# A change to a kernel

A Trainium2 kernel in Tile. Each change is traced through the code before it is run; then its result is given, and at the end why.

## The inputs

From the reference program:

~~~python
D_MODEL = 1024
BATCH = 1
SEQ = 1024
DEPTH = 1
MEM_LEN = 256
N_MLSTM_HEADS = 4
MLSTM_HEAD_DIM = 128
MLSTM_WIDTH = N_MLSTM_HEADS * MLSTM_HEAD_DIM
CONV_WIDTH = 4
MLSTM_CHUNK = 128
N_DIFF_HEADS = 4
DIFF_QK_DIM = 64
DIFF_V_DIM = 2 * DIFF_QK_DIM
DIFF_WIDTH = N_DIFF_HEADS * DIFF_V_DIM
Q_BLOCK = 128
N_MEM_HEADS = 4
MEM_HEAD_DIM = 128
MEM_WIDTH = N_MEM_HEADS * MEM_HEAD_DIM
MIX_WIDTH = MLSTM_WIDTH + DIFF_WIDTH + MEM_WIDTH
IN_WIDTHS = (MLSTM_WIDTH, MLSTM_WIDTH, MLSTM_WIDTH,
             2 * N_DIFF_HEADS * DIFF_QK_DIM, 2 * N_DIFF_HEADS * DIFF_QK_DIM, DIFF_WIDTH, DIFF_WIDTH,
             MEM_WIDTH, MEM_WIDTH)
IN_WIDTH = 4608
NORM_EPS = 1e-6
_first_inputs = first_inputs
_narrow_inputs = first_inputs
CHUNK = 64
LEFT_CHUNKS = 8
BAND = (LEFT_CHUNKS + 1) * CHUNK
ATT_HEADS = 8
ATT_HEAD_DIM = 64
ATT_WIDTH = ATT_HEADS * ATT_HEAD_DIM
MAX_REL_DIST = 128
SGU_CHUNK = 128
SGU_GROUPS = 4
SGU_WIDTH = 512
SGU_GROUP_DIM = SGU_WIDTH // SGU_GROUPS
def setup_inputs(seed=0):
    out = dict(first_inputs(seed))
    for name, value in second_inputs(seed + 1).items():
        if name != "x":
            out[name + "_2"] = value
    for name, value in third_inputs(seed + 2).items():
        if name != "x":
            out[name + "_3"] = value
    return out
def setup_inputs(seed=0):
    import zlib
    import numpy as np
    out = dict(_drawn_inputs(seed))
    spreads = {}
    factors = {}
    for name, (base, spread) in spreads.items():
        noise = np.random.default_rng([zlib.crc32(name.encode()), seed]).standard_normal(out[name].shape)
        drawn = base * np.exp(spread * noise) if base else spread * noise
        out[name] = __import__('jax').numpy.asarray(drawn.astype(out[name].dtype))
    for name, factor in factors.items():
        out[name] = (out[name] * factor).astype(out[name].dtype)
    return out
~~~

## The kernel

This version passes the check below. Parts that the changes do not touch are left out, as marked.

~~~python
from contextlib import ExitStack
import numpy as np
import concourse.bass as bass
import concourse.tile as tile
from concourse import mybir
F32 = mybir.dt.float32
F32R = mybir.dt.float32r
BF = mybir.dt.bfloat16
I32 = mybir.dt.int32
AF = mybir.ActivationFunctionType
OP = mybir.AluOpType
AX = mybir.AxisListType
PSUM = bass.MemoryType.PSUM
DRAM = bass.MemoryType.DRAM
NEG = -1.0e30
EPS = 1e-6
PRIO_E = 300
LEAD = dict(norm_g=1, norm_mix_2=3, norm_ffn_2=3, norm_mix_g_3=3, norm_mlp_g_3=3)
# ... lines 19 to 25 stand in the diff
_VECS = [
    ("norm_g", 8), ("conv_b", 4), ("mnorm_g", 4), ("skip_m", 4), ("dnorm_g", 4), ("mem_norm_g", 8),
    ("final_g", 8), ("conv_w", 16), ("norm_mix_2", 8), ("b_gate_2", 16), ("norm_ffn_2", 8),
    ("norm_final_2", 8), ("norm_mix_g_3", 8), ("lru_conv_w_3", 16), ("lru_conv_b_3", 4),
    ("lru_gate_a_b_3", 4), ("lru_gate_x_b_3", 4), ("lru_a_param_3", 4), ("cc_conv_b_3", 16),
    ("cc_ln_g_3", 4), ("cc_ln_b_3", 4), ("out_norm_lru_g_3", 4), ("out_norm_cc_g_3", 4),
    ("norm_mlp_g_3", 8), ("norm_final_g_3", 8),
]
_VOFF = {}
_o = 0
for _n, _c in _VECS:
    _VOFF[_n] = (_o, _c)
    _o += _c
NV = _o
class Weights:
    def __init__(self, K, ap):
        self.K, self.ap = K, ap
        self.n = ap.shape[0]
        self.loaded = self.split = self.given = 0
        self.raw, self.parts, self.paged = {}, {}, {}
    def load_to(self, i):
        K = self.K
        while self.loaded < min(i, self.n):
            t = self.paged.pop(self.loaded, lambda: K.wr.tile([128, 1024], F32, name="wraw"))()
            K.nc.sync.dma_start(t, self.ap[self.loaded])
            self.raw[self.loaded] = t
            self.loaded += 1
    def split_to(self, i):
        K = self.K
        while self.split < min(i, self.n):
            j = self.split
            self.load_to(j + 1)
            r = self.raw.pop(j)
            s = K.ws.tile([128, 2, 1024], F32R, name="wsplit")
            K.nc.scalar.copy(s[:, 0, :], r)
            K.nc.vector.tensor_sub(s[:, 1, :], r, s[:, 0, :].bitcast(F32))
            self.parts[j] = s
            self.split += 1
            self.load_to(j + 1 + K.wr_bufs)
    def take(self, n):
        j = self.given
        self.load_to(j + 2 * n)
        self.given = self.split = j + n
        return [self.raw.pop(j + i) for i in range(n)]
    def get(self, ahead=1):
        j = self.given
        self.given += 1
        self.split_to(j + 1 + ahead)
        return self.parts.pop(j)
class Kern:
    wr_bufs = 2
    ws_bufs = 4
    pages = 28
    def __init__(self, tc, A):
        self.tc, self.nc, self.A = tc, tc.nc, A
        self.sides = []
    def spawn(self, g):
        self.sides.append(g)
        return g
    def tick(self):
        for s in list(self.sides):
            try:
                next(s)
            except StopIteration:
                self.sides.remove(s)
    def finish(self, *gs):
        while any(g in self.sides for g in gs):
            self.tick()
    def behind(self, *ins):
        es = ExitStack()
        for i in ins:
            es.enter_context(self.tc.issue_after(i.ins))
        return es
    def page(self, shape=(128, 1024), dt=F32, name="pg"):
        return self.pg.tile(list(shape), dt, name=name, tag="pg")
    def xpage(self, shape=(128, 1024), dt=F32, name="px"):
        return self.px.tile(list(shape), dt, name=name, tag="px")
    def split_page(self):
        return self.page((128, 2, 512), F32R, "sp")
    def small(self, shape, dt=F32, name="sm", bufs=None):
# ... lines 106 to 115 left out
                sc = self.sc()
                yield sc[:, :512]
                yield sc[:, 512:]
    def tp(self):
        return self.ps_tp.tile([128, 512], F32, name="tp")
    def mm3(self, ps, w, woff, wn, x, xoff, xn, first, last):
        t = self.nc.tensor
        wh, wl = w[:, 0, woff:woff + wn], w[:, 1, woff:woff + wn]
        xh, xl = x[:, 0, xoff:xoff + xn], x[:, 1, xoff:xoff + xn]
        t.matmul(ps, wh, xh, start=first, stop=False)
        t.matmul(ps, wh, xl, start=False, stop=False)
        t.matmul(ps, wl, xh, start=False, stop=last)
    def split(self, dst, off, n, src, scale=None):
        nc = self.nc
        hi, lo = dst[:, 0, off:off + n], dst[:, 1, off:off + n]
        if scale is None:
            return nc.scalar.copy(hi, src), nc.vector.tensor_sub(lo, src, hi.bitcast(F32))
        return (nc.scalar.activation(hi, src, AF.Copy, scale=scale),
                nc.vector.scalar_tensor_tensor(lo, src, scale, hi.bitcast(F32), op0=OP.mult, op1=OP.subtract))
    def split2(self, dst, off, n, src):
        hi, lo = (d[:, off:off + n] for d in dst)
        self.nc.scalar.copy(hi, src)
        self.nc.vector.tensor_sub(lo, src, hi.bitcast(F32))
    def rsqrt(self, y, v, n, parts=128):
        nc = self.nc
        t = self.nsm.tile([128, 16], F32, name="rsq_t")[:parts, :n]
        nc.vector.tensor_scalar(t.bitcast(I32), v.bitcast(I32), 1, None, op0=OP.logical_shift_right)
        nc.vector.tensor_scalar(y.bitcast(I32), t.bitcast(I32), -1.0, 1597463007.0, op0=OP.mult, op1=OP.add)
        for _ in range(3):
            nc.vector.scalar_tensor_tensor(t, y, -0.5, y, op0=OP.mult, op1=OP.mult)
            nc.vector.tensor_mul(t, t, v)
            nc.vector.scalar_tensor_tensor(y, t, 1.5, y, op0=OP.add, op1=OP.mult)
    def square_sum(self, acc, src, first, scale=1.0, eng=None):
        nc = self.nc
        eng = eng or nc.vector
        if first:
            nc.scalar.activation(acc, src, AF.Square, scale=scale)
        else:
            t = self.half_tmp("sqt")
            nc.scalar.activation(t[:, :acc.shape[-1]], src, AF.Square, scale=scale)
            eng.tensor_add(acc, acc, t[:, :acc.shape[-1]])
    def half_tmp(self, name, dt=F32, bufs=2):
        return self.tmp.tile([128, 512], dt, name=name, tag="half")
    def sums_to_cols(self, ps, off, acc, n):
        for t in range(n):
            self.nc.tensor.matmul(ps[:, off + t:off + t + 1], acc[:, t * 128:(t + 1) * 128], self.ones[:, 0:1],
                                  start=True, stop=True)
    def bcast_cols(self, cols, n):
        ps = self.tp()
        for t in range(n):
            self.row_of(ps[:, t * 128:t * 128 + 128], cols[:, t:t + 1])
        return ps
    def row_of(self, out, col):
        self.nc.tensor.transpose(out, col.to_broadcast([128, 128]), self.ident)
    def gemm_fm(self, n_units, src, evict, halves=(0, 1), N=512, lag=1, gate=None, post=None, wait=None, ahead=True,
                group=0, behind=None):
        ws = []
        if group:
            bank, late = self.banks(), []
            def ends():
                while late:
                    evict(*late.pop(0))
            for h in halves:
                for g in range(0, lag, group):
                    us = range(g, min(g + group, lag))
                    while behind is not None and len(ws) == g and g not in behind:
                        yield
                    while len(ws) < us[-1] + 1:
                        with self.behind(*(behind[g] if behind is not None else ())):
                            ws.append(self.W.get(0))
                    if ahead and h == halves[-1] and us[-1] == lag - 1:
                        self.W.split_to(self.W.given + 1)
                    pss = [next(bank) for _ in us]
                    for k in range(8):
                        while wait is not None and (k, h) not in wait:
                            yield
                        for u in us:
                            self.mm3(pss[u - g], ws[u], k * 128, 128, src(k, h), 0, N, k == 0, k == 7)
                        if k == 7:
                            ends()
# ... lines 196 to 202 stand in the diff
                    for u in us if post is not None and h == halves[-1] else ():
                        f = post(u)(u, ws[u])
                        yield
                        f()
            order = []
        else:
            order = [(u, h) for h in halves for u in range(min(lag, n_units))]
            ws = [self.W.get(0) for _ in range(lag)] if lag > 1 else []
        order += [(u, h) for u in range(lag, n_units) for h in halves]
        for i, (u, h) in enumerate(order):
            while gate is not None and not gate(u):
                yield
            if u >= len(ws):
                ws.append(self.W.get())
            elif i == lag + 1 and lag > 1 and ahead:
                self.W.split_to(self.W.given + 1)
            ps = self.mm()
            for k in range(8):
                while wait is not None and (k, h) not in wait:
                    yield
                self.mm3(ps[:, :N], ws[u], k * 128, 128, src(k, h), 0, N, k == 0, k == 7)
                if k == 3 and N == 512:
                    yield
            with self.tc.high_priority(offset=PRIO_E):
                evict(u, h, ps)
            yield
            f = post(u) if post is not None and h == 1 else None
            if f is not None:
                f = f(u, ws[u])
                yield
                f()
    def gemm_tm(self, n_pairs, src, n_tok, evict):
        for u in range(n_pairs):
            w = [self.W.get(), self.W.get()]
            for j in range(n_tok):
                ps = self.mm()
                for k in range(8):
                    x, off = src(k, j)
                    self.mm3(ps[:, :256], x, off, 128, w[k // 4], (k % 4) * 256, 256, k == 0, k == 7)
                with self.tc.high_priority(offset=PRIO_E):
                    evict(u, j, ps[:, :256])
                yield
    def gemm_out(self, src, nk, evict, by_half=False, gate=None):
        if by_half:
            ws = [self.W.get(0) for _ in range(4)]
            order = [(u, m, h) for h in (0, 1) for u in range(4) for m in (0, 1)]
        else:
            ws = []
            order = [(u, m, h) for u in range(4) for m in (0, 1) for h in (0, 1)]
        for i, (u, m, h) in enumerate(order):
            if u >= len(ws):
                ws.append(self.W.get())
            if by_half and i >= 10:
                self.W.split_to(self.W.given + (i - 8) // 2)
            while gate is not None and not gate(h):
                yield
            ps = self.mm()
            for k in range(nk):
                self.mm3(ps, ws[u], k * 256 + m * 128, 128, src(k, h), 0, 512, k == 0, k == nk - 1)
            with self.tc.high_priority(offset=PRIO_E):
                evict(2 * u + m, h, ps)
            yield
    def block_tokens(self, u, xs, gens, B, pages):
        nc = self.nc
        for k in range(4):
            B["B11", k], B["B21", k], B["B22", k] = xs[k, 0], xs[k + 4, 0], xs[k + 4, 1]
        def part(n, k, src):
            t = B[n, k] = pages[n]()
            self.split(t, 0, 512, src)
        for k in range(4):
            nc.vector.tensor_sub(u(k, 0), u(k, 1), u(k, 0))
            nc.gpsimd.tensor_sub(u(k, 1), u(k + 4, 1), u(k, 1))
            part("T1", k, u(k, 0))
            if k % 2:
                yield
        for k in range(4):
            nc.vector.tensor_sub(u(k + 4, 1), u(k + 4, 1), u(k, 0))
            nc.gpsimd.tensor_sub(u(k + 4, 0), u(k + 4, 0), u(k + 4, 1))
            part("T2", k, u(k + 4, 1))
            if k % 2:
# ... lines 283 to 376 left out
    def norm_gen(self, h, u, g, xs, acc, acc2=None, fg=None, r_d=None, lead=1, stay=False):
        nc = self.nc
        n2 = 8 if fg is not None else 4
        for _ in range(lead):
# ... lines 381 to 383 left out
        if fg is not None:
# ... lines 385 to 388 left out
        if fg is not None:
# ... lines 390 to 392 left out
        if fg is not None:
# ... lines 394 to 399 left out
        for k in range(8):
# ... lines 401 to 403 left out
            xs[k, h] = x
# ... lines 405 to 407 left out
        if fg is not None:
# ... lines 409 to 447 left out
    def v(self, name, k=None, n=1):
        o, c = _VOFF[name]
        return self.vec[:, o:o + c] if k is None else self.vec[:, o + k:o + k + n]
# ... lines 451 to 459 left out
        for _ in range(4):
# ... lines 461 to 474 left out
    def block1(self):
# ... lines 476 to 487 left out
        xs = {}
# ... lines 489 to 494 left out
        def x_gen(h):
# ... lines 496 to 503 left out
            yield from self.norm_gen(h, uu, v("norm_g"), xs, acc, lead=LEAD["norm_g"])
# ... lines 505 to 529 left out
        for _ in self.gemm_fm(4, lambda k, h: mview(k), ev_km, halves=(0,), N=256):
# ... lines 531 to 533 left out
        for _ in self.gemm_tm(2, lambda k, j: (mview(k), j * 128), 2, ev_vm):
# ... lines 535 to 545 left out
        src = lambda k, h: xs[k, h]
        for _ in self.gemm_fm(4, src, ev_xm, lag=LAG, wait=xs):
# ... lines 548 to 560 left out
        for _ in self.gemm_tm(2, lambda k, j: (xs[k, j // 4], (j % 4) * 128), 8, ev_om):
            self.tick()
        def ev_z(dst, name):
            def ev(u, h, ps):
# ... lines 565 to 568 left out
            return ev
        for d, n in ((self.szm_d, "szm"), (self.szc_d, "szc"), (self.szd_d, "szd")):
            for _ in self.gemm_fm(4, src, ev_z(d, n)):
# ... lines 572 to 585 left out
        def mem_lane(us):
            for u in us:
# ... lines 588 to 590 left out
        mh = [self.spawn(mem_lane(us)) for us in ((0, 2), (1, 3))]
        for _ in self.gemm_fm(4, src, ev_qc):
# ... lines 593 to 615 left out
        for _ in self.gemm_fm(12, src, ev_d, gate=lambda u: u < 6 or ("odd", u // 3 - 2) in self.have):
# ... lines 617 to 632 left out
        for d in (self.yc_d, self.ym_d):
# ... lines 634 to 636 left out
            if d is self.yc_d:
# ... lines 638 to 649 left out
    def seam(self, u, src, nk, ev_add, fg, g, spill=None, gate=None, stay=False):
        nc, v = self.nc, self.v
        xs = {}
        acc, acc2 = self.page(name="acc"), None
        if fg is not None:
# ... lines 655 to 657 left out
        def ev(m, h, ps):
            ev_add(m, h, ps)
            s = slice(h * 512, h * 512 + 512)
            if spill is not None:
                nc.sync.dma_start(spill[m][:, s], uu(m, h))
            self.square_sum(acc[:, s], uu(m, h), m == 0, eng=nc.gpsimd)
            if fg is not None:
                self.square_sum(acc2[:, s], uu(m, h), m == 0, v(fg, m), eng=nc.gpsimd)
            if m == 7:
                gens.append(self.spawn(self.norm_gen(
                    h, uu, v(g), xs, acc[:, s], acc2[:, s] if fg is not None else None,
                    v(fg) if fg is not None else None, spill[8] if fg is not None else None, LEAD[g], stay)))
        for _ in self.gemm_out(src, nk, ev, by_half=True, gate=gate):
            self.tick()
        return xs, gens
# ... lines 673 to 812 left out
    def mlstm_head(self, h):
# ... lines 814 to 853 left out
        for g in (0, 4):
# ... lines 855 to 876 left out
            for c in range(4):
# ... lines 878 to 881 left out
                if C is None:
# ... lines 883 to 895 left out
            for c in range(4):
                if Cs[c] is None:
# ... lines 898 to 1025 left out
                nc.scalar.copy(od[:, i * 256:i * 256 + 256], acc[:, :256])
                self.p_free += 2
                yield
            self.have.add(("odd", hd))
            self.spawn(self.diff_end(hd, od))
    def diff_end(self, hd, od):
        nc, v = self.nc, self.v
        ps = self.tp()
        for h in (0, 1):
            t = self.half_tmp("osq")
            nc.scalar.activation(t, od[:, h * 512:h * 512 + 512], AF.Square)
            self.sums_to_cols(ps, 4 * h, t, 4)
        r = self.small([128, 16], F32, "dv", 2)
        nc.vector.tensor_scalar(r[:, :8], ps[:, :8], 1.0 / 128, EPS, op0=OP.mult, op1=OP.add)
        self.rsqrt(r[:, 8:], r[:, :8], 8)
        z = [self.half_tmp("zl") for _ in (0, 1)]
        for h in (0, 1):
            nc.sync.dma_start(z[h], self.szd_d[hd][:, h * 512:h * 512 + 512])
        yield
        spill = self.xs_live
        for h in (0, 1):
            bps = self.bcast_cols(r[:, 8 + 4 * h:12 + 4 * h], 4)
            o = od[:, h * 512:h * 512 + 512]
            nc.vector.scalar_tensor_tensor(o, o, v("dnorm_g", hd), bps, op0=OP.mult, op1=OP.mult)
            nc.vector.tensor_mul(o, o, z[h])
            if spill:
                nc.sync.dma_start(self.yd_d[hd][:, h * 512:h * 512 + 512], o)
            else:
                self.yd[hd, h] = self.split_page()
                self.split(self.yd[hd, h], 0, 512, o)
            yield
        if spill:
            self.have.add(("yd_d", hd))
    def gelu2(self, dst, ps):
        nc = self.nc
        nc.scalar.activation(dst, ps, AF.Square, scale=0.044715 ** 0.5)
        nc.vector.scalar_tensor_tensor(dst, dst, 1.0, ps, op0=OP.add, op1=OP.mult)
        nc.scalar.activation(dst, dst, AF.Tanh, scale=(2.0 / np.pi) ** 0.5)
        nc.vector.scalar_tensor_tensor(dst, dst, 1.0, ps, op0=OP.add, op1=OP.mult)
    def block2(self, xs, gens):
        nc, A, tc, v = self.nc, self.A, self.tc, self.v
        D = lambda n, k: self.dr.tile([k, 128, 1024], F32, name=n)
        att_d, ug_d, t_d = D("att_d", 4), D("ug_d", 4), D("t_d", 16)
        vs_d = self.dr.tile([8, 128, 512], F32, name="vs_d")
        nc.vector.tensor_scalar(v("b_gate_2"), v("b_gate_2"), 0.5, None, op0=OP.mult)
        src = lambda k, h: xs[k, h]
        self.have = have = set()
        with ExitStack() as ph:
            e = ph.enter_context
            self.sm = e(tc.tile_pool(name="sm2", bufs=2))
            self.ap = e(tc.tile_pool(name="ap", bufs=2))
            self.bt = e(tc.tile_pool(name="bt", bufs=2))
            self.ptp = e(tc.tile_pool(name="ptp", bufs=8))
            self.pt_free = 8
            kd, qd, vd, bias = {}, {}, {}, {}
            def ev_d(i, h, ps):
                hp, what = divmod(i, 3)
                if what < 2:
                    d = (kd, qd)[what]
                    d[hp, h] = self.split_page()
                    self.split(d[hp, h], 0, 512, ps, None if what == 0 else 0.125)
                else:
                    t = self.half_tmp("vt")
                    nc.scalar.copy(t, ps)
                    tp = self.tp()
                    for j in range(4):
                        nc.tensor.transpose(tp[:, j * 128:(j + 1) * 128], t[:, j * 128:(j + 1) * 128], self.ident)
                    vd[hp, h] = self.split_page()
                    self.split(vd[hp, h], 0, 512, tp)
                    if h == 0:
                        bias[hp] = self.bt.tile([128, 2, 640], F32, name="bias")
                        nc.gpsimd.dma_start(bias[hp], A["bias2"][hp])
                    have.add(("kqv", hp, h))
            def lane(js):
                for hp in range(4):
                    for j in js:
                        while ("kqv", hp, j // 4) not in have:
                            yield
                        yield from self.att_tile(hp, j, qd, kd, vd, bias[hp], att_d)
                        have.add(("att", hp, j))
# ... lines 1106 to 1112 stand in the diff
                t = self.half_tmp("gt")[:, :256]
                self.gelu2(t, ps)
                nc.sync.dma_start(vs_d[j][:, u * 256:u * 256 + 256], t)
            for _ in self.gemm_tm(2, lambda k, j: (xs[k, j // 4], (j % 4) * 128), 8, ev_vs):
                self.tick()
            def ev_u(u, h, ps):
                t = self.half_tmp("gt")
                self.gelu2(t, ps)
                nc.sync.dma_start(ug_d[u][:, h * 512:h * 512 + 512], t)
            for _ in self.gemm_fm(4, src, ev_u):
                self.tick()
            self.finish(*lanes)
        self.px_es = ph = ExitStack()
        self.sm = ph.enter_context(tc.tile_pool(name="sm2b", side="right", bufs=1))
        self.px = ph.enter_context(tc.tile_pool(name="px2", side="right", bufs=8))
        ys = {}, {}
        raw = {}
        sg = self.spawn(self.sgu_gen(vs_d, ug_d, ys[1], raw))
        rl = self.spawn(self.att_reload(att_d, ys[0]))
        def ev_gate(u, h, ps):
            t = self.half_tmp("gl")
            nc.scalar.activation(t, ps, AF.Tanh, scale=0.5, bias=v("b_gate_2", u))
            nc.sync.dma_start(t_d[u][:, h * 512:h * 512 + 512], t)
        for _ in self.gemm_fm(16, src, ev_gate):
            self.tick()
        self.finish(sg, rl)
        for h in (0, 1):
            for k in (2, 3):
                ys[1][k, h] = self.split_page()
                self.split(ys[1][k, h], 0, 512, raw[k][:, h * 512:h * 512 + 512])
        u2 = []
        mg = {}
        uu = lambda k, h: u2[k][:, h * 512:h * 512 + 512]
        def ev_add(m, h, ps):
            nc.vector.scalar_tensor_tensor(uu(m, h), ps, 0.5, uu(m, h), op0=OP.mult, op1=OP.add)
        part = {}
        def br(m0):
            for m in (m0, m0 + 1):
                for h in (0, 1):
                    for b in (0, 1):
                        t = self.half_tmp("gl")
                        nc.gpsimd.dma_start(t, t_d[8 * b + m][:, h * 512:h * 512 + 512])
                        ps = self.mm()
                        for k in range(4):
                            self.mm3(ps, part[b], k * 256 + (m - m0) * 128, 128, ys[b][k, h], 0, 512, k == 0, k == 3)
                        nc.vector.scalar_tensor_tensor(t, t, 1.0, ps, op0=OP.add, op1=OP.mult)
                        if b == 0:
                            t0 = t
                        yield
                    nc.vector.tensor_add(t0, t0, t)
                    mg[m % 4, h] = self.split_page()
                    self.split(mg[m % 4, h], 0, 512, t0)
        ru = self.spawn(self.residual(u2, self.x1_d, v("final_g"), self.xpage, "u2"))
        for grp in (0, 1):
            for m0 in (4 * grp, 4 * grp + 2):
                part[0], part[1] = self.W.get(), self.W.get()
                for _ in br(m0):
                    self.tick()
            if grp == 0:
                self.finish(ru)
                m4 = dict(mg)
                for _ in self.gemm_out(lambda k, h: m4[k, h], 4, ev_add):
                    self.tick()
        u2_d, hid_d = D("u2_d", 8), D("hid2_d", 22)
        xs, gens = self.seam(u2, lambda k, h: mg[k, h], 4, ev_add, None, "norm_ffn_2", u2_d, stay=True)
        def store(m, h, t):
            nc.sync.dma_start(hid_d[m][:, h * 512:h * 512 + 512], t)
        B = {}
        px = ExitStack()
        extra = px.enter_context(tc.tile_pool(name="px2x", side="right", bufs=3))
        def page(shape=(128, 1024), name="pg"):
            pool = extra if name == "wraw2" or (name == "ssum" and not B.get("s")) else self.px
            B["s"] = name == "ssum" or B.get("s")
            return pool.tile(list(shape), F32, name=name, tag="px")
        for i in range(20):
            self.W.paged[self.W.given + 5 + 2 * i] = lambda: page(name="wraw2")
        at = {}
        def ev_up(i, h, ps):
            m, what = divmod(i, 2)
            if what == 0:
                at[m, h] = self.half_tmp("silu")
                self.silu2(at[m, h], ps)
            else:
                t = at[m, h]
                nc.vector.tensor_mul(t, t, ps)
                store(m, h, t)
        def out(i, block, t, ps):
            if block in ("C11", "C12"):
                z = self.half_tmp("silu")
                nc.scalar.activation(z, t, AF.Tanh, scale=0.5)
                nc.vector.scalar_tensor_tensor(t, z, 1.0, t, op0=OP.add, op1=OP.mult)
            elif block == "C22":
                nc.vector.tensor_mul(t, t, ps)
                store(2 + i, 1, t)
            else:
                nc.vector.tensor_mul(t, t, ps)
                store(2 + i, 0, t)
        self.block_up(uu, xs, gens, B, dict.fromkeys(("T1", "T2", "T3", "T4"), self.split_page), ev_up)
        for _ in self.block_gemm(20, B, page, out):
            self.tick()
        px.close()
        hid = {}
        self.down = 0
        dl = self.spawn(self.down_loads(u2, u2_d, (self.xpage, self.page), hid, hid_d, FF_GROUPS))
        m0 = 0
        for gi, n in enumerate(FF_GROUPS):
            src3 = lambda k, h, m0=m0: hid[m0 + k, h]
            self.down = gi
            while (m0 + n - 1, 1) not in hid:
                self.tick()
            if gi + 1 < len(FF_GROUPS):
                if gi + 2 == len(FF_GROUPS):
                    mg = self.spawn(self.meta_norm())
                for _ in self.gemm_out(src3, n, ev_add):
                    self.tick()
            else:
                self.finish(mg, dl)
                self.x2_d = self.dr.tile([9, 128, 1024], F32, name="x2_d")
                r = self.seam(u2, src3, n, ev_add, "norm_final_2", "norm_mix_g_3", self.x2_d)
            m0 += n
        return u2, r
    def block_up(self, u, xs, gens, B, pages, ev):
        def blocks():
            while any(g in self.sides for g in gens):
# ... lines 1237 to 1243 stand in the diff
        nc = self.nc
        t0 = max(0, j - 4)
        nt = j + 1 - t0
        n = 128 * nt
        while self.pt_free < nt:
            yield
        self.pt_free -= nt
        o = 512 - 128 * (4 - t0) if j >= 4 else 0
        segs = [(max(t0, 4 * b), min(j + 1, 4 * b + 4)) for b in (0, 1) if max(t0, 4 * b) < min(j + 1, 4 * b + 4)]
        p = self.ap.tile([128, 2, 640], F32, name="p")
        st = self.small([128, 8], F32, "ast")
        qt = qd[hp, j // 4]
        qs = slice((j % 4) * 128, (j % 4) * 128 + 128)
        pss = [self.sc(), self.sc()]
        for a, b in segs:
            w = slice(o + (a - t0) * 128, o + (b - t0) * 128)
            ks = slice((a % 4) * 128, (a % 4) * 128 + (b - a) * 128)
            kt = kd[hp, a // 4]
            for i, (x, y) in enumerate(((0, 0), (0, 1), (1, 0))):
                for hd in (0, 1):
                    P = slice(64 * hd, 64 * hd + 64)
                    nc.tensor.matmul(pss[hd][:, w], qt[P, x, qs], kt[P, y, ks], start=i == 0, stop=i == 2)
        for hd in (0, 1):
            ps = pss[hd]
            nc.vector.tensor_tensor_reduce(p[:, hd, :n], ps[:, o:o + n], bias[:, hd, 640 - n:], 1.0, -3.0e38,
                                           OP.add, OP.max, st[:, hd:hd + 1])
            nc.vector.tensor_scalar(st[:, 2 + hd:3 + hd], st[:, hd:hd + 1], -1.0, None, op0=OP.mult)
            nc.scalar.activation(p[:, hd, :n], p[:, hd, :n], AF.Exp, bias=st[:, 2 + hd:3 + hd],
                                 accum_out=st[:, 4 + hd:5 + hd])
        nc.vector.reciprocal(st[:, 6:8], st[:, 4:6])
        for hd in (0, 1):
            nc.vector.tensor_scalar(p[:, hd, :n], p[:, hd, :n], st[:, 6 + hd:7 + hd], None, op0=OP.mult)
        yield
        yield
        pts = []
        for b in range(0, nt, 2):
            tp = self.tp()
            w = min(2, nt - b)
            for i in range(w):
                for hd in (0, 1):
                    nc.tensor.transpose(tp[:, i * 256 + hd * 128:i * 256 + hd * 128 + 128],
                                        p[:, hd, (b + i) * 128:(b + i) * 128 + 128], self.ident)
            for i in range(w):
                t = self.ptp.tile([128, 2, 256], F32R, name="pt")
                self.split(t, 0, 256, tp[:, i * 256:i * 256 + 256])
                pts.append(t)
            yield
        tp = self.tp()
        for i in range(nt):
            kt = t0 + i
            self.mm3(tp[:, :256], vd[hp, kt // 4], (kt % 4) * 128, 128, pts[i], 0, 256, i == 0, i == nt - 1)
        t = self.small([128, 128], F32, "ao")
        for hd in (0, 1):
            P = slice(64 * hd, 64 * hd + 64)
            nc.scalar.copy(t[P, :], tp[P, hd * 128:hd * 128 + 128])
        nc.sync.dma_start(att_d[hp][:, j * 128:j * 128 + 128], t)
        self.pt_free += nt
        yield
    def att_reload(self, d, y):
        for k in range(4):
            for h in (0, 1):
                t = self.half_tmp("rl")
                self.nc.gpsimd.dma_start(t, d[k][:, h * 512:h * 512 + 512])
                yield
                y[k, h] = self.split_page()
                self.split(y[k, h], 0, 512, t)
                yield
    def sgu_gen(self, vs_d, ug_d, ys, raw):
        nc, A = self.nc, self.A
        wt = self.xpage((128, 4, 128), name="sguw")
        nc.gpsimd.dma_start(wt, A["sguw"])
        nc.gpsimd.affine_select(wt, wt, pattern=[[0, 4], [1, 128]], compare_op=OP.is_ge, fill=0.0, base=0,
                                channel_multiplier=-1)
        gb = self.xpage((128, 2, 512), name="sgugb")
        bs = self.xpage((128, 4, 128), name="sgubs")
        for t, n in ((gb[:, 0, :], "sgug"), (gb[:, 1, :], "sgub"), (bs, "sgubs")):
            a = A[n]
            nc.gpsimd.dma_start(t, bass.AP(tensor=a.tensor, offset=a.offset, ap=[[0, 128]] + [[1, 512]])
                                if n != "sgubs" else bass.AP(tensor=a.tensor, offset=a.offset,
                                                             ap=[[0, 128], [128, 4], [1, 128]]))
# ... lines 1324 to 1394 left out
    def block3(self, u2, xs, gens):
        nc, A, tc, v = self.nc, self.A, self.tc, self.v
        self.have = have = set()
        src = lambda k, h: xs[k, h]
# ... lines 1399 to 1413 left out
        self.log1p(q[:, 4:8], q[:, 0:4], q[:, 8:12], q[:, 12:16])
        nc.vector.tensor_scalar(q[:, 0:4], ap, -1.0, 0.0, op0=OP.mult, op1=OP.max)
        nc.vector.tensor_add(q[:, 0:4], q[:, 0:4], q[:, 4:8])
        nc.vector.tensor_scalar(sp[:, 0:4], q[:, 0:4], 4.0, None, op0=OP.mult)
        nc.vector.tensor_scalar(sp[:, 4:8], q[:, 0:4], -4.0, None, op0=OP.mult)
        self.sp3 = sp
        self.lrug = self.small([128, 2, 4, 128], F32, "lrug")
        nc.gpsimd.dma_start(self.lrug, A["lrug"])
        self.cm = self.small([128, 4, 4, 8], F32, "cm")
        nc.vector.memset(self.cm, 0.0)
        self.lm = self.small([128, 4, 16], F32, "lm")
        vmt = self.small([128, 4, 16], F32, "vmt")
        gl_d = self.dr.tile([4, 128, 1024], F32, name="gl_d")
        c_d = self.dr.tile([4, 128, 4, 264], F32, name="c_d")
        vt, self.ct, self.xl, self.xc = {}, {}, {}, {}
        yl = []
        def meta(u, w):
            what, m = units[u]
            ps = self.mm()
            for k in range(8):
                nc.tensor.matmul(ps[:, :256], self.mz[:, k, :], w[:, :, k * 128:k * 128 + 128],
                                 start=k == 0, stop=k == 7)
            t = self.half_tmp("mS")
            nc.scalar.copy(t[:48, :256], ps[:48, :256])
            def fin():
                tp = self.tp()
                nc.tensor.matmul(tp[:, :16], t[:48, :128], sel, start=True, stop=False)
                nc.tensor.matmul(tp[:, :16], t[:16, 128:256], self.ident[:16, :16], start=False, stop=True)
                if what == "v":
                    nc.vector.tensor_copy(vmt[:, m, :], tp[:, :16])
                elif what == "g":
                    z = self.nsm.tile([128, 16], F32, name="zz")
                    nc.scalar.activation(z, tp[:, :16], AF.Tanh, scale=0.5)
                    ph = lambda t: t.rearrange("p (a q) -> p q a", q=4)
                    nc.vector.scalar_tensor_tensor(self.cm[:, m, :, 4:8], ph(z), 1.0, ph(vmt[:, m, :]),
                                                   op0=OP.add, op1=OP.mult)
                    nc.sync.dma_start(c_d[m][:, :, 0:8], self.cm[:, m])
                    for q in range(4):
                        nc.sync.dma_start(self.ct[m][32 * q:32 * q + 32],
                                          c_d[m][:, q, :].rearrange("(g c) t -> c g t", g=4))
                else:
                    nc.vector.tensor_copy(self.lm[:, m, :], tp[:, :16])
                have.add(("meta", what, m))
            return fin
        units = UNITS_3
        def ev(u, h, ps):
            what, m = units[u]
            s = slice(h * 512, h * 512 + 512)
            if what == "v":
                vt[m, h] = self.half_tmp("vt3")
                nc.scalar.copy(vt[m, h], ps)
            elif what == "g":
                t = self.half_tmp("g3")
                nc.scalar.activation(t, ps, AF.Tanh, scale=0.5)
                if h == 0:
                    self.ct[m] = (c0 if m == 0 else self.px).tile([128, 4, 264], F32, name="ct", tag="px")
                c = self.half_tmp("cq").rearrange("p (q t) -> p q t", q=4)
                ph = lambda t: t.rearrange("p (t q) -> p q t", q=4)
                nc.vector.scalar_tensor_tensor(c, ph(t), 1.0, ph(vt[m, h]), op0=OP.add, op1=OP.mult)
                nc.sync.dma_start(c_d[m][:, :, 8 + h * 128:136 + h * 128], c)
                have.add(("ct", m, h))
            elif what == "x":
                if h == 0:
                    self.xl[m] = self.page(name="xl")
                nc.scalar.copy(self.xl[m][:, s], ps)
                have.add(("xl", m, h))
            else:
                t = self.half_tmp("g3")
                self.gelu2(t, ps)
                if len(yl) > m:
                    self.lru_gate(yl[m], m, h, t)
                else:
                    nc.sync.dma_start(gl_d[m][:, s], t)
                    have.add(("gl", m, h))
                have.add(("l", m, h))
        self.ys = {}
        self.hl, self.co = {}, {}
        self.conv_taps(0)
        self.spawn(self.conv_in())
        cg = [self.spawn(self.conv_gen(h)) for h in (0, 1)]
# ... lines 1494 to 1500 stand in the diff
        px = ExitStack()
        self.px = px.enter_context(tc.tile_pool(name="px3", side="right", bufs=7))
        have.add("px3")
        u0, u3 = LAG_3, []
        for i, q in enumerate(SEQ_3):
            n = len(" ".join(SEQ_3[:i + 1]).split()) - u0
            for _ in self.gemm_fm(n, src, lambda u, h, ps: ev(u + u0, h, ps),
                                  post=lambda u: (lambda j, w: meta(j + u0, w)) if units[u + u0][0] != "l" else None):
                self.tick()
            u0 += n
            if u0 == len(units) and self.xs_live:
                self.xs_live = False
                ru = self.spawn(self.residual(u3, self.x2_d, v("norm_final_2"), self.page, "u3"))
            for _ in self.conv_pair((2 * i, 2 * i + 1)):
                self.tick()
        uu = lambda k, h: u3[k][:, h * 512:h * 512 + 512]
        def ev_add(m, h, ps):
            nc.vector.tensor_add(uu(m, h), uu(m, h), ps)
        self.finish(ru)
        for _ in self.gemm_out(lambda k, h: self.ys[k, h], 4, ev_add, True, lambda h: (3, h) in self.ys):
            self.tick()
        u3_d = self.dr.tile([8, 128, 1024], F32, name="u3_d")
        hid_d = self.dr.tile([32, 128, 1024], F32, name="hid3_d")
        xs, gens = self.seam(u3, lambda k, h: self.ys[4 + k, h], 4, ev_add, None, "norm_mlp_g_3", u3_d,
                             lambda h: (7, h) in self.ys, True)
        self.finish(*cg)
        px.close()
        es.close()
        px = ExitStack()
        self.px = px.enter_context(tc.tile_pool(name="px4", side="right", bufs=11))
        def store(m, h, t):
            nc.sync.dma_start(hid_d[m][:, h * 512:h * 512 + 512], t)
        for i in range(14):
            self.W.paged[self.W.given + 5 + 2 * i] = lambda i=i: (self.page if i else self.xpage)(name="wraw2")
        def relu2(m, h, t, x):
            nc.vector.scalar_tensor_tensor(t, x, 0.0, x, op0=OP.max, op1=OP.mult)
            store(m, h, t)
        def ev_up(i, h, ps):
            t = self.half_tmp("hd")
            nc.scalar.activation(t, ps, AF.Relu)
            nc.vector.tensor_mul(t, t, t)
            store(i, h, t)
        def out(i, block, t, ps):
            if block == "C21":
                t = self.half_tmp("hd")
                nc.scalar.activation(t, ps, AF.Relu)
                nc.vector.tensor_mul(t, t, t)
                store(4 + 2 * i + 1, 0, t)
            else:
                relu2(4 + 2 * i + (block == "C22"), block != "C11", t, t)
        B, hid = {}, {}
        xsp = lambda: self.xpage((128, 2, 512), F32R, "sp")
        self.block_up(uu, xs, gens, B, dict(T1=self.split_page, T2=xsp, T3=xsp, T4=self.split_page), ev_up)
        first = [self.xpage, self.xpage]
        def page(shape=(128, 1024), name="pg"):
            return (first.pop() if first else self.page)(shape, F32, name)
        for _ in self.block_gemm(14, B, page, out):
            self.tick()
        self.down = 0
        self.spawn(self.down_loads(u3, u3_d, (self.page, self.xpage), hid, hid_d, (4,) * 8))
        for gi in range(8):
            m0 = 4 * gi
            src3 = lambda k, h, m0=m0: hid[m0 + k, h]
            self.down = gi
            while (m0 + 3, 1) not in hid:
                self.tick()
            if gi < 7:
                for _ in self.gemm_out(src3, 4, ev_add):
                    self.tick()
            else:
                self.final(u3, src3)
        px.close()
    def final(self, u3, src):
        nc, v = self.nc, self.v
        ws = [self.W.get(0) for _ in range(4)]
        gens = []
        for o, n in FINAL:
            acc = self.page((128, n), name="acc")
            h, off = divmod(o, 512)
            for m in range(8):
                ps = self.mm()
                for k in range(4):
                    self.mm3(ps[:, :n], ws[m // 2], k * 256 + m % 2 * 128, 128, src(k, h), off, n, k == 0, k == 3)
# ... lines 1584 to 1611 left out
    def conv_in(self):
        for m in range(4):
            while not {("meta", "g", m), "px3"} <= self.have:
# ... lines 1615 to 1755 left out
    def conv4(self, out, x, hist, n, m):
# ... lines 1757 to 1762 left out
        for s in (1, 2, 3):
            nc.vector.scalar_tensor_tensor(out[:, s:], x[:, :n - s], w(s), out[:, s:], op0=OP.mult, op1=OP.add)
            if hist is not None:
                nc.vector.scalar_tensor_tensor(out[:, :s], hist[:, 16 - s:], w(s), out[:, :s], op0=OP.mult, op1=OP.add)
    def lru_gen(self, ys):
        nc, v = self.nc, self.v
        ma, mb, mx, mt = (self.small([128, 4, 16], F32, n) for n in ("lma", "lmb", "lmx", "lmt"))
        for m in range(4):
            while ("meta", "x", m) not in self.have or ("xl", m, 1) not in self.have:
# ... lines 1772 to 1814 left out
    def run(self):
        tc, nc, A = self.tc, self.nc, self.A
        with ExitStack() as es:
# ... lines 1818 to 1829 left out
            with ExitStack() as ph:
                self.sm = ph.enter_context(tc.tile_pool(name="sm1", bufs=1))
                self.consts()
                u, (xs, gens) = self.block1()
            u, (xs, gens) = self.block2(xs, gens)
            self.block3(u, xs, gens)
# ... lines 1836 to 1949 left out
~~~

## The check

Each version is built for the chip and then run in the instruction-level simulator with its race detector on. The run must end, and the outputs must be finite and agree with the reference within bounds. A version can fail by a data race, a semaphore race, a deadlock, NaN or inf, wrong values, a read of memory that it has not written, or a refusal by the build. The simulator fills memory that was never written with NaN and refuses most reads of bytes that still belong to an earlier tile. Tile gives a tile its slot at its first write; tiles of one tag take their slots in the order in which the code first writes them, while other ready work may be reordered; a deadlock over slots is found when the kernel is built.

## Change 1, to the kernel above

~~~diff
--- before.py
+++ after.py
@@ -19,7 +19,7 @@
 LEAD_F = 2
 FINAL = (0, 512), (512, 256), (768, 256)
 FF_GROUPS = (2, 4, 4, 4, 4, 4)
-LAG = 3
+LAG = 4
 LAG_3 = 4
 SEQ_3 = ["v0 g0 x0 v1 g1 x1 v2", "g2 x2 v3 g3 x3 l0 l1 l2 l3"]
 UNITS_3 = [(c[0], int(c[1])) for q in SEQ_3 for c in q.split()]
@@ -196,7 +196,7 @@
                         if k % 2 or len(us) > 2:
                             yield
                     late += [(u, h, pss[u - g]) for u in us]
-                    if group > 3 or (h == halves[-1] and us[-1] == lag - 1):
+                    if group > 3 or post is not None or (h == halves[-1] and us[-1] == lag - 1):
                         with self.tc.high_priority(offset=PRIO_E):
                             ends()
                     yield
@@ -1106,7 +1106,7 @@
             lanes = [self.spawn(lane(js)) for js in ((0, 3, 4, 7), (1, 2, 5, 6))]
             done = lambda hp: all(("att", hp, j) in have for j in range(8))
             for _ in self.gemm_fm(12, src, ev_d, lag=LAG, gate=lambda u: u < 6 or done(u // 3 - 2),
-                                  wait=xs, group=LAG):
+                                  wait=xs, group=2):
                 self.tick()
             self.finish(*gens)
             def ev_vs(u, j, ps):
@@ -1237,7 +1237,7 @@
                 yield
             yield from self.block_tokens(u, xs, gens, B, pages)
         tg = self.spawn(blocks())
-        for _ in self.gemm_fm(4, lambda k, h: xs[k, h], ev, lag=4, wait=xs, ahead=False, group=4):
+        for _ in self.gemm_fm(4, lambda k, h: xs[k, h], ev, lag=4, wait=xs, ahead=False, group=2):
             self.tick()
         self.finish(tg, *gens)
     def att_tile(self, hp, j, qd, kd, vd, bias, att_d):
@@ -1494,7 +1494,7 @@
         self.lacc = self.page((128, 2, 512), name="lacc")
         self.spawn(self.lru_gen(yl))
         lg = self.spawn(self.lru_out(gl_d, yl))
-        for _ in self.gemm_fm(LAG_3, src, ev, lag=LAG_3, post=lambda u: meta, wait=xs, group=LAG_3):
+        for _ in self.gemm_fm(LAG_3, src, ev, lag=LAG_3, post=lambda u: meta, wait=xs, group=2):
             self.tick()
         self.finish(*gens)
         self.px_es.close()
~~~

### Trace

1. The diff, hunk by hunk.
 - `LAG` 3 to 4: block1 `ev_xm` GEMM (no group) and block2 `ev_d` GEMM; touches tag `wsplit` and unit order.
 - Evict condition gains `post is not None`: timing of `ends()` over PSUM banks.
 - block2 `group=LAG` to `group=2`: PSUM banks, `pg` tag, lanes.
 - `block_up` group 4 to 2: evicts become late.
 - block3 group 4 to 2 with `post`: banks, `wsplit`, `half` tag.

2. block1, `lag=4`, four units. `ws = [self.W.get(0) for _ in range(lag)]` makes four `wsplit` tiles; `ws_bufs = 4`. The order is (0..3, h0), (0..3, h1). Does a fifth split block? At i = 5, unit 1 h1, `elif i == lag + 1` calls `split_to(given+1)`. Its slot is that of `ws[0]`, last read at i = 4, already written in the code. The extra list `(u, h) for u in range(lag, n_units)` is empty. The body of `ev_xm` is left out; it now gets (3, h0) before (0, h1), where it already got (2, h0) before (0, h1).

3. block2 group path, `lag=4, group=2`. The trips are h0 units 0,1; h0 units 2,3; h1 units 0,1; h1 units 2,3. Evicts: units 0,1 h0 at k = 7 of trip 2; units 2,3 h0 at k = 7 of trip 3; units 0,1 h1 at k = 7 of trip 4; units 2,3 h1 right after trip 4, as `us[-1] == lag - 1`. Nothing stays in `late`. At most 2 pending plus 2 new banks are live; the passing version had 3 + 3.

4. Weights there: four gets, then `split_to(given+1)` before trip 4. `ws[0]` was last read in trip 3, so its slot comes free. Afterwards `order` is (4,0),(4,1),(5,0),(5,1),(6,0),(6,1)... with `len(ws)` 4, so u = 4 takes `W.get()`. At i = 5, (6,1), the `elif` runs, but `get()` at i = 4 already split one ahead, so nothing happens.

5. Can early evicts starve the `pg` tag? Two pages, `kd[0,0]` and `qd[0,0]`, are now written in trip 2, possibly before `xs[k,1]`. If u fills eight pages, the count is 8 + 8 xs h0 + 2 accumulators + 2 = 20 of 28, leaving eight for xs h1. Units 2,3 h0 come only after `wait` has seen (7,1). Later two heads use 12 pages beside 16 for xs, 28 in all, and `u < 6 or done(u // 3 - 2)` holds unit 6 back until head 0 is finished. The norm's middle lines are left out.

6. Do lanes now meet pending banks? Unit 2 h0 sets `("kqv", 0, 0)` at k = 7 of trip 3, so `att_tile` asks for two `sc` tiles while units 0,1 h1 may sit in an `sc` tile until trip 4. Does that close a cycle? The pending evict is `self.split(d[hp, h], ...)`: a ScalarE copy and a VectorE subtract that need trip 3's matmuls and a page, neither of which depends on the attention tile. Tile may run it ahead of the blocked attention matmuls, after which the slot is free. If trip 4's banks are `sc` instead, they follow attention tiles whose reads are in the same step. No cycle closes. Both evicting engines may read PSUM by the Trainium skill (PSUM), and Tile orders same-bank access.

7. Head order: unit 3 is `kd[1,h]`, written before lanes of head 1 pass `("kqv", 1, ...)`, which only unit 5 sets. `bias[0]` is made at unit 2 h0, before the lane reads it.

8. `block_up`, lag 4, group 2, `ahead=False`, no post. Evict order stays u0,u1,u2,u3 per half. In block2, `at[m, h]` is written by the even unit and read by the odd one in the same `ends()`. `ev_up` touches no u page that `block_tokens` rewrites. The last trip flushes `late`.

9. block3, units v0 g0 x0 v1. With `post` set, every trip flushes at once, so `meta(0)` and `meta(1)` run after their h1 evicts, before x0, v1 h1. `meta` for g reads `vmt[:, 0, :]`, written by meta v0 just before, and `self.ct[0]`, made at g0 h0. `vt[0,1]` is consumed by g0 h1 in the same flush; only `vt[1,0]` is held beside `mS`, fewer `half` tiles than before. The fifth split comes in the last trip, after `meta(0)` has read `ws[0]`.

10. Weighing. The riskiest new access is the attention lanes' `sc` tiles over pending banks; step 6 closes it, since the evict depends on earlier matmuls and a page, neither of which depends on the attention tile. The left-out `ev_xm` and `banks` bodies remain as residual risk, of a deadlock. The forecast is a pass.

Verdict before the run: it passes the check (chance of passing: 80 in 100).

### Result

The version passed the check. It also gave the right result on a Trainium2 chip.

## Why change 1 passed

A near version produced NaN or inf:

~~~text
NonfiniteError: c_d_18259 has 16384 nan elements, 48.484848484848484%
~~~

From that version to this one:

~~~diff
--- before.py
+++ after.py
@@ -197,5 +197,5 @@
                             yield
                     late += [(u, h, pss[u - g]) for u in us]
-                    if group > 3 or (h == halves[-1] and us[-1] == lag - 1):
+                    if group > 3 or post is not None or (h == halves[-1] and us[-1] == lag - 1):
                         with self.tc.high_priority(offset=PRIO_E):
                             ends()
~~~

The fragile place is the grouped GEMM in block3, now `group=2` with `post=lambda u: meta`. Its third trip computes v0 and g0 for h = 1, and `post` follows in that same trip. For g0, `fin` loads `c_d[m][:, q, :]`, all 264 columns, into `self.ct[m]`. Columns 0:8 come from `self.cm` just before. `ev` writes columns 8:136 at h = 0 and 136:264 at h = 1.

So g0's h = 1 evict must be written before `fin`. The clause `post is not None` calls `ends()` before the post loop and ensures that. The earlier kernel was protected by `group=LAG_3`, which is 4, so `group > 3` held.

Without the clause, g0 h = 1 stays in `late` until k = 7 of the fourth trip, after `fin`. The message fits exactly: 128 × 128 = 16384 NaN out of 128 × 264 = 33792 elements is 48.4848 percent, the h = 1 columns 136:264 of one `c_d[0][:, q, :]` read. The load precedes the store in code order, so a dependency tracker ordering by access history makes the store wait for the load; the load then finds the simulator's NaN fill. The deciding order comes from the code; the message confirms it.

The trace in hindsight. The forecast was right. Step 9 decided it, with "every trip flushes at once, so `meta(0)` and `meta(1)` run after their h1 evicts", but it missed what depends on that order. Its words that `meta` for g "reads" `self.ct[0]` are false: `fin` writes `self.ct[m]` by DMA and reads `self.cm`, `vmt` and all 264 columns of `c_d[m][:, q, :]`.

Step 10 then ranked the `sc` tiles as the riskiest access, while the near version's fault lay in `c_d`. That access was not new either: the earlier kernel also yields after `ends()` at k = 7 of its h = 1 trip, when the lanes may start and that trip's three banks are not yet evicted. Step 9's `half` count holds for the third trip only: in the fourth, `vt[1, 1]` is held beside `vt[1, 0]` and `mS`, as before the change. The other counts checked hold. Step 2 rested on the left-out `ev_xm`, step 5 on left-out norm lines and an assumed eight u pages, and step 6 on the partly shown `banks`. The pass shows that no deadlock arises there.

To carry over. When a grouped loop's evicts are delayed, check each callback that runs after a group for loads, through DRAM included, of what the delayed evicts of that same group still have to store.
